# A change to a kernel

A Trainium2 kernel in raw Bass. Each change is traced through the code before it is run; then its result is given, and at the end why.

## The inputs

From the reference program:

~~~python
D_MODEL = 1024
BATCH = 1
SEQ = 512
DEPTH = 1
HEAD_DIM = 64
D_MIX = D_MODEL
D_ATTN = D_MIX // 2
D_SGU = D_MIX - D_ATTN
N_ATTN_HEADS = D_ATTN // HEAD_DIM
N_SGU_GROUPS = D_SGU // HEAD_DIM
SGU_GROUP_DIM = D_SGU // N_SGU_GROUPS
D_IN_PROJ = 3 * D_ATTN + 2 * D_SGU
DILATED_BRANCHES = ((128, 1), (512, 4), (2048, 16))
SGU_CHUNK = 128
D_FF = 4 * D_MODEL
N_REL_BUCKETS = 32
REL_MAX_DISTANCE = 1024
RMS_EPS = 1e-6
LN_EPS = 1e-5
NEG_INF = -1e30
DEPTH_2 = 2
CHUNK = 64
EPS = 1e-6
D_CONV = D_MODEL // 2
N_CONV_GROUPS = 4
CONV_WIDTH = 31
D_POOL = D_MODEL // 2
POOL_WINDOWS = (2, 4, 8, 16)
N_POOL_GROUPS = len(POOL_WINDOWS)
POOL_GROUP = D_POOL // N_POOL_GROUPS
HG_HEADS = 8
HG_DK = D_MODEL // HG_HEADS
HG_DV = HG_DK
D_HG = HG_HEADS * HG_DK
D_FF_2 = -(-8 * D_MODEL // (3 * 256)) * 256
N_EVEN = (DEPTH_2 + 1) // 2
N_ODD = DEPTH_2 // 2
_drawn_inputs = setup_inputs
def setup_inputs(seed=0):
    out = dict(first_inputs(seed))
    for name, value in second_inputs(seed + 1).items():
        if name != "x":
            out[name + "_2"] = value
    return out
def setup_inputs(seed=0):
    import zlib
    import numpy as np
    out = dict(_drawn_inputs(seed))
    spreads = {}
    factors = {'sgu_ln_b': 4.551,
     'cp_dw_b_2': 8.0,
     'cp_ln_g_2': 3.489,
     'cp_ln_b_2': 8.0,
     'cp_pool_scale_2': 2.801,
     'hg_gn_g_2': 3.664}
    for name, (base, spread) in spreads.items():
        noise = np.random.default_rng([zlib.crc32(name.encode()), seed]).standard_normal(out[name].shape)
        drawn = base * np.exp(spread * noise) if base else spread * noise
        out[name] = __import__('jax').numpy.asarray(drawn.astype(out[name].dtype))
    for name, factor in factors.items():
        out[name] = (out[name] * factor).astype(out[name].dtype)
    return out
~~~

## The kernel

This version passes the check below. Parts that the changes do not touch are left out, as marked.

~~~python
import math
from contextlib import ExitStack
import numpy as np
import concourse.bass as bass
from concourse import mybir
ALU = mybir.AluOpType
ACT = mybir.ActivationFunctionType
F32 = mybir.dt.float32
F32R = mybir.dt.float32r
I32 = mybir.dt.int32
P = 128
SEQ = 512
D = 1024
KT = D // P
# ... lines 15 to 66 left out
for _name, _n in VECTORS:
    COL[_name] = sum(n for _, n in VECTORS[:len(COL)])
N_VEC = sum(n for _, n in VECTORS)
# ... lines 70 to 91 left out
    def before(self, name, tag, turn=0):
# ... lines 93 to 132 left out
def build(nc, x, w, vec, sgu_w, sgu_b, rel_bias, dw_w, pool_w, ident_c, onehot_c, lnmult_c,
          poolinv_c, mask_c, diag_c, shifted_c, fold_c, scratch, phased, out):
    banks = bank_plan()
    nth, before = banks.nth, banks.before
    with ExitStack() as ctx:
# ... lines 138 to 141 left out
        ident = sb("ident", [P, P])
# ... lines 143 to 150 left out
        h_hi = sb("h_hi", [P, KT, SEQ], F32R)
        h_lo = sb("h_lo", [P, KT, SEQ], F32R)
# ... lines 153 to 170 left out
        m_hi = sb("m_hi", [P, KT, SEQ], F32R)
        m_lo = sb("m_lo", [P, KT, SEQ], F32R)
# ... lines 173 to 263 left out
        ps = ctx.enter_context(nc.psum_tensor("ps", [P, 8, 512], F32))
# ... lines 265 to 292 left out
        hi_ready = sem("hi_ready")
        lo_ready = sem("lo_ready")
# ... lines 295 to 414 left out
        def _(sp):
            for t in range(TT):
                sp.dma_start(xin[:, t, :], x[t * P:(t + 1) * P, :]).then_inc(x_in[t], 16)
                if t == 0:
                    sp.dma_start(ident[:, :], ident_c).then_inc(gains_in, 16)
# ... lines 420 to 537 left out
        def _(pool):
# ... lines 539 to 593 left out
            for j in range(4):
                pool.wait_ge(pout_hi, j + 1)
                pool.tensor_tensor(m_lo[:, 4 + j, :], pout[:, j, :], m_hi[:, 4 + j, :].bitcast(F32), ALU.subtract)\
# ... lines 597 to 614 left out
        def _(act):
# ... lines 616 to 648 left out
            def h_parts(n, i, ready, name, off=0, units={}):
                for k in range(KT):
# ... lines 651 to 654 left out
                    act.activation(h_hi[:, k, :], xT[:, k, :], ACT.Copy, scale=vecs[:, c:c + 1]).then_inc(hi_ready, 1)
                    square(i, k, xT[:, k, :])
            def h_parts_late_squares(n, i, name, first):
                squares = {0: (0,), 1: (1,), 4: (2,), 5: (3,), 6: (4, 5), 7: (6, 7)}
                for k in range(KT):
# ... lines 660 to 662 left out
                    if k == 0:
                        act.wait_ge(x_half, n)
                        act.activation(h_hi[:, 0, first_cols], xT[:, 0, first_cols], ACT.Copy, scale=vecs[:, c:c + 1])
                    cols = slice(0, SEQ) if k else second_cols
                    act.wait_ge(x_ready, KT * (n - 1) + k + 1)
                    act.activation(h_hi[:, k, cols], xT[:, k, cols], ACT.Copy, scale=vecs[:, c:c + 1]).then_inc(hi_ready, 1)
# ... lines 669 to 692 left out
            def first_hi(k):
                act.wait_ge(h32_ready, k + 1)
                act.activation(h_hi[:, k, :], bank("start", ("tmp", k % 2)), ACT.Copy).then_inc(hi_ready, 1)
# ... lines 696 to 750 left out
            def pair_high(p):
                act.wait_ge(filled[7], nth("att", "o", p))
                act.activation(tile_of(m_hi, p), bank("att", "o"), ACT.Copy).then_inc(o_hi, 1)
            def attend(p, u_count, units, before_it, following=None):
# ... lines 755 to 783 left out
                act.activation(tile_of(m_hi, 4 + p), ug[:, :], ACT.Copy).then_inc(sg_hi, 1)
# ... lines 785 to 834 left out
            def ffn_up(j0, g, turn_of_bank, par, turn=0, per=0, begin=0, middle=None):
# ... lines 836 to 840 left out
                for m in range(4):
                    act.wait_ge(drained[banks.bank(stage, ("m", m))], nth(stage, ("m", m), turn_of_bank))
                    act.activation(m_hi[:, 4 * par + m, :], relu[:, m % 2, :], ACT.Square).then_inc(hid_hi, 1)
# ... lines 844 to 914 left out
            def pool_out(j):
# ... lines 916 to 921 left out
                act.activation(m_hi[:, 4 + j, :], pout[:, j, :], ACT.Copy).then_inc(pout_hi, 1)
# ... lines 923 to 943 left out
            for j in range(4):
# ... lines 945 to 949 left out
                act.activation(m_hi[:, j, :], csq[:, j, :], ACT.Copy).then_inc(cs_hi, 1)
# ... lines 951 to 954 left out
            def glu(layer):
                first, stage = U_GLU[layer], f"glu{layer}"
                done = 2 * GLU_GROUPS * layer
                def up(j0, g, par, turn, per, middle=None, begin=0):
# ... lines 959 to 965 left out
                    for i in range(2):
                        act.wait_ge(ghid_ready, g * 2 + (done + i + 1))
                        act.activation(m_hi[:, 2 * par + i, :], ghid[:, i, :], ACT.Copy).then_inc(ghid_hi, 1)
# ... lines 969 to 1007 left out
            def head_out(n):
                act.wait_ge(ho_ready, n + 1)
                act.activation(tile_of(m_hi, n), ho[:, :], ACT.Copy).then_inc(ho_hi, 1)
# ... lines 1011 to 1067 left out
            h_parts(5, 7, out_done_is("hgout"), "norm_ffn_g_2", KT, {5: (U_GLU[1], 0)})
            glu(1)
            for k in range(KT):
                glu_x(1)(k)
                square(8, k, xT[:, k, :])
                c = COL["final_g_2"] + k
                act.activation(yT[:, k, :], xT[:, k, :], ACT.Copy, scale=vecs[:, c:c + 1]).then_inc(y_ready, 1)
            act.wait_ge(filled[3], nth("end", "sum"))
            act.activation(yrs[:, :], bank("end", "sum")[:, 0:TT], ACT.Ln, bias=eps6[:, :], scale=1.0 / D)\
                .then_inc(drained[3], 1)
            act.wait_ge(drained[3], nth("end", "sum"))
            act.activation(yrs[:, :], yrs[:, :], ACT.Exp, scale=-0.5).then_inc(yrs_ready, 1)
            act.wait_ge(yrs_ready, 1)
            for t, h in OUT_ORDER[0::2]:
                b = banks.bank("end", ("y", t, h))
                act.wait_ge(filled[b], nth("end", ("y", t, h)))
                act.activation(otok[:, t, h * D // 2:(h + 1) * D // 2], ps[:, b, :], ACT.Copy, scale=yrs[:, t:t + 1])\
                    .then_inc(drained[b], 1)
        @block.tensor
        def _(pe):
            def unit(first, j, xh, xl, kts, stage, tags, starts, stops, turn=0, per=0, order=(0, 1, 2, 3), use=None,
                     wait_tile=None, by_tile=None, part=slice(0, 8), begun=None):
                use = turn if use is None else use
                by_tile = stops if by_tile is None else by_tile
                u = first + j
                s = u % RING
                pe.wait_ge(unit_lo, turn * per + (u + 1))
                begun = part.start > 0 if begun is None else begun
                tiles = [(a, m) for m in order for a in range(2)] if by_tile else [(a, m) for a in range(2) for m in order]
                for a, m in tiles[part]:
                    if wait_tile and m == order[0]:
                        wait_tile(a)
                    b = banks.bank(stage, tags[m])
                    if starts and a == 0:
                        pe.wait_ge(drained[b], before(stage, tags[m], use))
                    for i, (wt, xt) in enumerate(((wlo, xh), (whi, xl), (whi, xh))):
                        last = stops and a == 1 and i == 2
                        mm = pe.matmul(ps[:, b, :], wt[:, s, a, m * P:(m + 1) * P], xt[:, kts[a], :],
                                       start=starts and a == 0 and i == 0, stop=last)
                        if not begun:
                            mm.then_inc(unit_begun, 1)
                            begun = True
                        if last:
                            mm.then_inc(filled[b], 1)
            def unit_high_first(first, j, kts, stage, tags, n, order):
                u = first + j
                s = u % RING
                pe.wait_ge(unit_lo, u + 1)
                for a in range(2):
                    pe.wait_ge(hi_ready, KT * n + kts[a] + 1)
                    for m in order:
                        b = banks.bank(stage, tags[m])
                        if j == 0 and a == 0:
                            pe.wait_ge(drained[b], before(stage, tags[m]))
                        for i, wt in enumerate((wlo, whi)):
                            mm = pe.matmul(ps[:, b, :], wt[:, s, a, m * P:(m + 1) * P], h_hi[:, kts[a], :],
                                           start=j == 0 and a == 0 and i == 0, stop=False)
                            if m == order[0] and a == 0 and i == 0:
                                mm.then_inc(unit_begun, 1)
                    pe.wait_ge(lo_ready, KT * (n - 1) + kts[a] + 1)
                    for m in order:
                        b = banks.bank(stage, tags[m])
                        last = j == 3 and a == 1
                        mm = pe.matmul(ps[:, b, :], whi[:, s, a, m * P:(m + 1) * P], h_lo[:, kts[a], :],
                                       start=False, stop=last)
                        if last:
                            mm.then_inc(filled[b], 1)
            def group(first, j0, stage, tags, turn=0, per=0, order=(0, 1, 2, 3), use=None, n=None, between=None,
                      halfway=None, half=3):
                for j in range(4):
                    def tile(a, j=j):
                        k = 2 * j + a
                        if n == 0:
                            pe.wait_ge(h32_lo, k + 1)
                        else:
                            pe.wait_ge(lo_ready, KT * (n - 1) + k + 1)
                    for part in (slice(0, 4), slice(4, 8)) if j == half and halfway else (slice(0, 8),):
                        unit(first, j0 + j, h_hi, h_lo, (2 * j, 2 * j + 1), stage, tags, j == 0, j == 3, turn, per, order,
                             use, tile if n is not None else None, j == 3 and n is None, part)
                        if halfway and part.stop == 4:
# ... lines 1148 to 1156 stand in the diff
                if i == 1:
                    pe.wait_ge(sq_used, KT * i - 1)
                    pe.matmul(ps[:, b, :], ones[:, :], ss[:, :], start=True, stop=False)
                    pe.wait_ge(sq_ready, KT * i)
                    pe.matmul(ps[:, b, :], ones[:, :], sq[:, 1, :], start=False, stop=True).then_inc(filled[b], 1)
                elif i == 3:
                    pe.wait_ge(sq_used, KT * i - 2)
                    pe.matmul(ps[:, b, :], ones[:, :], ss[:, :], start=True, stop=False)
                    pe.wait_ge(sq_ready, KT * i - 1)
                    pe.matmul(ps[:, b, :], ones[:, :], sq[:, 0, :], start=False, stop=False)
                    pe.wait_ge(sq_ready, KT * i)
                    pe.matmul(ps[:, b, :], ones[:, :], sq[:, 1, :], start=False, stop=True).then_inc(filled[b], 1)
                elif i >= 5:
                    pe.wait_ge(round_ones_set, 1)
                    pe.wait_ge(ss_top_ready, i - 4)
                    pe.matmul(ps[:, b, :], round_ones[:, :], ss_parts[:, 0, :], start=True, stop=False)
                    pe.wait_ge(ss_rest_ready, i - 4)
                    pe.matmul(ps[:, b, :], round_ones[:, :], ss_parts[:, 1, :], start=False, stop=True).then_inc(filled[b], 1)
                else:
                    pe.wait_ge(sq_used, KT * i)
                    pe.matmul(ps[:, b, :], ones[:, :], ss[:, :], start=True, stop=True).then_inc(filled[b], 1)
            up_tags = [("m", m) for m in range(4)]
            pe.wait_ge(set_up, 1)
            for _ in range(8):
                pe.matmul(ps[:, 0, 0:P], ones[:, :], ones[:, :], start=True, stop=True)
            pe.wait_ge(gains_in, 16 * 2)
            pe.transpose(bank("start", "vec")[:, 0:N_VEC], vrows[:, :], ident[0:N_VEC, 0:N_VEC]).then_inc(filled[4], 1)
            def x_turned(t, tiles):
                for k in tiles:
                    if t == 0:
                        pe.wait_ge(drained[k], before("start", ("x", k)))
                    mm = pe.transpose(ps[:, k, t * P:(t + 1) * P], xin[:, t, k * P:(k + 1) * P], ident[:, :])
                    if t == TT - 1:
                        mm.then_inc(filled[k], 1)
            early = (4, 0, 5, 6, 1, 2, 3)
            pe.wait_ge(x_in[0], 16)
            x_turned(0, early)
            for t in range(1, TT):
                pe.wait_ge(x_in[t], 16)
                x_turned(t, early)
            pe.wait_ge(drained[4], before("start", "rs"))
            for t in range(TT):
                pe.wait_ge(xdiag_ready, t + 1)
                mm = pe.matmul(ps[:, 4, t * P:(t + 1) * P], ones[:, :], xdiag[:, t, :], start=True, stop=True)
            mm.then_inc(filled[4], 1)
            def unit_high_part_first(j):
                s = (U_ZV + j) % RING
                pe.wait_ge(unit_hi, U_ZV + j + 1)
                for a in range(2):
                    k = 2 * j + a
                    pe.wait_ge(hi_ready, k + 1)
                    for m in range(4):
                        if j == 0 and a == 0:
                            pe.wait_ge(drained[m], before("zv", ("m", m)))
                        mm = pe.matmul(ps[:, m, :], whi[:, s, a, m * P:(m + 1) * P], h_hi[:, k, :],
                                       start=j == 0 and a == 0, stop=False)
                        if a == 0 and m == 0:
                            mm.then_inc(unit_begun, 1)
                    pe.wait_ge(h32_lo, k + 1)
                    for m in range(4):
                        pe.matmul(ps[:, m, :], whi[:, s, a, m * P:(m + 1) * P], h_lo[:, k, :], start=False, stop=False)
                    pe.wait_ge(unit_lo, U_ZV + j + 1)
                    for m in range(4):
                        last = j == 3 and a == 1
                        mm = pe.matmul(ps[:, m, :], wlo[:, s, a, m * P:(m + 1) * P], h_hi[:, k, :], start=False, stop=last)
                        if last:
                            mm.then_inc(filled[m], 1)
            pe.wait_ge(rel_in, 16 * 3)
            for i in range(2):
                mm = pe.matmul(bank("start", "rel")[32 * i:32 * i + N_HEADS, :], relb[:, 0:N_HEADS], onehot[:, i * 512:(i + 1) * 512],
                               start=True, stop=True)
            mm.then_inc(filled[7], 1)
            unit_high_part_first(0)
            for t in range(TT):
                x_turned(t, (7,))
            for j in range(1, 4):
                unit_high_part_first(j)
            pe.wait_ge(small_in, 16 * 2)
            pe.wait_ge(drained[5], before("small", "taps"))
            pe.transpose(bank("small", "taps")[:, 0:4 * TAPS], trows[:, :], ident[0:4 * TAPS, 0:4 * TAPS])\
                .then_inc(filled[5], 1)
            for i in range(2):
                pe.wait_ge(drained[4 + i], before("small", f"ws{i}"))
                for g in range(4):
                    mm = pe.transpose(ps[:, 4 + i, g * P:(g + 1) * P], wsin[:, 4 * i + g, :], ident[:, :])
# ... lines 1242 to 1252 left out
            for j in range(4):
                pe.wait_ge(drained[4 + j], before("sgu", ("vt", j)))
                pe.wait_ge(sgu_y, j + 1)
                for t in range(TT):
                    mm = pe.transpose(ps[:, 4 + j, t * P:(t + 1) * P], gv[:, j, t * P:(t + 1) * P], ident[:, :])
# ... lines 1258 to 1275 left out
                    pe.wait_ge(k_zero, 2)
                    pe.wait_ge(qk_lo, p * 4 + (2 * e + 2))
                pe.wait_ge(drained[b], before("att", ("s", i), p))
                pe.matmul(ps[:, b, :], q_parts[:, e, cols], k_lo[:, e, :], start=True, stop=False)
                pe.matmul(ps[:, b, :], q_parts[:, e, cols], k_his[:, e, :], start=False, stop=True).then_inc(filled[b], 1)
            def values_turned(p):
                pe.wait_ge(drained[2], nth("qkv0", ("m", 2)) + p)
                pe.wait_ge(drained[6], before("att", "vtok", p))
                for t in range(TT):
                    mm = pe.transpose(ps[:, 6, t * P:(t + 1) * P], vT[:, t * P:(t + 1) * P], ident[:, :])
                mm.then_inc(filled[6], 1)
            def values(p):
                pe.wait_ge(drained[6], nth("att", ("t", 6), p))
                pe.wait_ge(drained[7], before("att", "o", p))
                for k in range(TT):
                    for e in range(2):
                        mm = pe.matmul(ps[own_rows(e), 7, :], vtok[:, k * P + HEAD_DIM * e:k * P + HEAD_DIM * (e + 1)],
                                       probT[:, e, k, :], start=k == 0, stop=k == TT - 1)
                mm.then_inc(filled[7], 1)
            def attend(p, piece, before_it, following=None,
                       cuts=(0, 2, 4, 6, 8, 10, 12, 14, 16, 18, 20, 22, 24, 28, 30, 32)):
                def dense(n):
                    lo, hi = cuts[n], cuts[n + 1]
                    for j in range(4):
                        part = slice(max(lo - 8 * j, 0), min(hi - 8 * j, 8))
                        if part.start < part.stop:
                            piece(j, part)
                def turn(i):
                    b, s = 6 + i % 2, banks.bank("att", ("s", i))
                    pe.wait_ge(drained[s], nth("att", ("s", i), p))
                    pe.wait_ge(drained[b], before("att", ("t", i), p))
                    for k in range(TT):
                        mm = pe.transpose(ps[:, b, k * P:(k + 1) * P], prob[:, i % 2, k * P:(k + 1) * P], ident[:, :])
                    mm.then_inc(filled[b], 1)
                if before_it is not None:
                    values(before_it)
                values_turned(p)
                dense(0)
                for i in range(6):
                    scores(i + 2, p)
                    dense(1 + 2 * i)
                    turn(i)
                    if i < 5:
                        dense(2 + 2 * i)
                dense(12)
                turn(6)
                dense(13)
                turn(7)
                if following is not None:
                    scores(0, following)
                dense(14)
                if following is not None:
                    scores(1, following)
            def head_units(j0, j, part, turn=0, per=0):
                unit(U_QKV + j0, j, h_hi, h_lo, (2 * j, 2 * j + 1), "qkv", up_tags, j == 0, j == 3, turn, per,
                     use=turn + (j0 // 4 - 1), part=part)
            order = ((4, 5), (0, 1), (6, 7), (2, 3))
            def out_unit(first, stage, j, part=slice(0, 8), wait_tile=None, by_tile=None):
                h = j // 4
                unit(first, j, m_hi, m_lo, order[j % 4], stage, [("h", h, m) for m in range(4)], j % 4 == 0, j % 4 == 3,
                     part=part, wait_tile=wait_tile, by_tile=by_tile)
            def wout_early(j, part):
                if j == 0:
                    pe.wait_ge(sg_lo, 2)
                if j == 1:
                    pe.wait_ge(drained[7], nth("att", "o", 1))
                if j == 2:
                    pe.wait_ge(sg_lo, 4)
                out_unit(U_WOUT, "wout", j, part)
            scores(0, 0)
            scores(1, 0)
            mixes()
            attend(0, lambda j, part: head_units(4, j, part), None, 1)
            with pe.Fori(0, PAIRS - 2) as r:
                attend(r + 1, lambda j, part: head_units(8, j, part, r, 4), r, r + 2)
            attend(PAIRS - 1, wout_early, PAIRS - 2, None, (0, 2, 4, 5, 7, 8, 10, 11, 13, 14, 15, 16, 17, 20, 21, 24))
            values(PAIRS - 1)
            out_unit(U_WOUT, "wout", 3, wait_tile=lambda a: pe.wait_ge(drained[7], nth("att", "o", PAIRS - 2 + a)),
                     by_tile=False)
            for j in range(4, 8):
# ... lines 1356 to 1362 stand in the diff
                for j in range(4):
                    h, i = j // 2, j % 2
                    def tile(a):
                        pe.wait_ge(hid_lo, g * 4 + (2 * i + a + 1))
                    kt = 4 * par + 2 * i
                    unit(U_FFN, j0 + j, m_hi, m_lo, (kt, kt + 1), "ffndown", [("d", h, m) for m in range(4)],
                         i == 0, i == 1, turn, per, use=g, wait_tile=tile)
            def norm_after(i, last):
                return lambda j: norm_sum(i) if j == last else None
            for j in range(4):
                unit_high_first(U_FFN, j, (2 * j, 2 * j + 1), "ffn0", up_tags, 1, (0, 1, 2, 3))
            norm_sum(2)
            with pe.Fori(0, FFN_GROUPS // 2 - 1) as i:
                ffn_up(4, i * 2, i, 16)
                ffn_down(8, i * 2, 0, i, 16)
                ffn_up(12, i * 2 + 1, i, 16)
                ffn_down(16, i * 2 + 1, 1, i, 16)
            ffn_up(8 * FFN_GROUPS - 12, FFN_GROUPS - 2)
            ffn_down(8 * FFN_GROUPS - 8, FFN_GROUPS - 2, 0)
# ... lines 1382 to 1388 stand in the diff
            group(U_CPIN, 4, "cpin", [("g", 2, m) for m in range(4)])
            group(U_CPIN, 8, "cpin", [("g", 1, m) for m in range(4)], order=(3, 1, 2, 0))
            def pool_product(j):
                b = banks.bank("cpin", ("pool", j))
                pe.wait_ge(drained[b], before("cpin", ("pool", j)))
                pe.wait_ge(pdiff_ready, j + 1)
                pe.matmul(ps[:, b, :], poolw[:, j, :], pdiff[:, j, :], start=True, stop=True).then_inc(filled[b], 1)
            def conv_phases(e):
                b = banks.bank("cpin", ("conv", e))
                pe.wait_ge(drained[b], before("cpin", ("conv", e)))
                pe.wait_ge(phase_in[e], 16)
                for g in range(PHASES):
                    for s in range(SHIFTS):
                        mm = pe.matmul(ps[:, b, g * P:(g + 1) * P], conv_tables[e][:, g * SHIFTS + s, :],
                                       blocks[:, e, g, LAG - s:LAG - s + P], start=s == 0, stop=s == SHIFTS - 1)
                mm.then_inc(filled[b], 1)
            def cpout(j, part=slice(0, 8), begun=None):
                h, kt = CPOUT_ORDER[j]
                def tile(a):
                    pe.wait_ge(cs_lo, kt + a + 1)
                unit(U_CPOUT, j, m_hi, m_lo, (kt, kt + 1), "cpout", [("h", h, m) for m in range(4)], kt == 4, kt == 2,
                     wait_tile=tile if j in (4, 5) else None, by_tile=kt == 2 or j in (2, 3), part=part, begun=begun)
            pe.wait_ge(set_up, 6)
            pe.wait_ge(table_ready, 2 * PHASES)
            conv_phases(0)
            pe.wait_ge(poolw_in, 16)
            for j in range(4):
                pool_product(j)
            conv_phases(1)
            pe.wait_ge(pout_lo, 2)
            cpout(0)
            pe.wait_ge(pout_lo, 4)
            cpout(1, slice(0, 4))
            b = banks.bank("cpin", "mean")
            pe.wait_ge(drained[b], before("cpin", "mean"))
            pe.wait_ge(csum_step, 3)
            pe.matmul(bank("cpin", "mean"), ones[:, :], csum[:, :], start=True, stop=True).then_inc(filled[b], 1)
            cpout(1, slice(4, 8))
            cpout(2, slice(0, 4))
            cpout(3, slice(0, 4), True)
            b = banks.bank("cpin", "var")
            pe.wait_ge(drained[b], before("cpin", "var"))
            pe.wait_ge(csum_step, 6)
            pe.matmul(bank("cpin", "var"), ones[:, :], csum[:, :], start=True, stop=True).then_inc(filled[b], 1)
            cpout(2, slice(4, 8))
            cpout(3, slice(4, 8), False)
            for j in range(4, 8):
                cpout(j)
            def glu(layer, n):
                first, stage = U_GLU[layer], f"glu{layer}"
                done = 2 * GLU_GROUPS * layer
                def up(j0, g, turn, per):
                    group(first, j0, stage, up_tags, turn, per, (0, 2, 1, 3), g)
                def down(j0, g, par, turn, per):
                    for h in range(2):
                        def tile(a):
                            pe.wait_ge(ghid_lo, g * 2 + (done + a + 1))
                        unit(first, j0 + h, m_hi, m_lo, (2 * par, 2 * par + 1), stage,
                             [("d", h, m) for m in range(4)], True, True, turn, per, use=g, wait_tile=tile)
                group(first, 0, stage, up_tags, 0, 0, (0, 2, 1, 3), 0, n, norm_after(5 + 2 * layer, 2))
                with pe.Fori(0, GLU_GROUPS // 2) as i:
                    up(4, i * 2 + 1, i, 12)
                    down(8, i * 2, 0, i, 12)
                    up(10, i * 2 + 2, i, 12)
                    down(14, i * 2 + 1, 1, i, 12)
                down(6 * GLU_GROUPS - 2, GLU_GROUPS - 1, 0, 0, 0)
            glu(0, 3)
            head_order = (1, 3, 0, 2)
            group(U_HGIN, 0, "hgin", up_tags, order=head_order, n=4, between=norm_after(6, 2))
            def head_sum(n, in_parts=True):
                pe.wait_ge(drained[4], before("hg", "sum", n))
                if in_parts:
                    pe.wait_ge(round_ones_set, 1)
                    pe.wait_ge(hsq_top_ready, n + 1)
                    pe.matmul(ps[:, 4, :], round_ones[:, :], hsq_top[:, :], start=True, stop=False)
                    pe.wait_ge(hsq_rest_ready, n + 1)
                    pe.matmul(ps[:, 4, :], round_ones[:, :], hsq_rest[:, :], start=False, stop=True).then_inc(filled[4], 1)
                else:
                    pe.wait_ge(hsq_ready, n + 1)
                    pe.matmul(ps[:, 4, :], ones[:, :], hsq[:, :], start=True, stop=True).then_inc(filled[4], 1)
            def core(n, dense, before_it, between=((4, 6), (6, 9), (9, 12), (12, 15), (15, 17), (17, 19), (19, 21), (21, 23),
# ... lines 1470 to 1477 left out
                for t in range(TT):
                    mm = pe.transpose(ps[:, 5, t * P:(t + 1) * P], iT[:, t * P:(t + 1) * P], ident[:, :])
# ... lines 1480 to 1498 left out
                for t in range(3):
                    mm = pe.transpose(ps[:, 5, t * P:(t + 1) * P], kk[:, t * P:(t + 1) * P], ident[:, :])
# ... lines 1501 to 1506 left out
                for w_ in range(2):
                    mm = pe.transpose(ps[:, 7, w_ * P:(w_ + 1) * P], score[:, w_, 0, :], ident[:, :])
# ... lines 1509 to 1531 left out
            def head_tiles(j0, turn=0, per=0, use=None):
                def piece(j, part):
                    unit(U_HGIN + j0, j, h_hi, h_lo, (2 * j, 2 * j + 1), "hgin", up_tags, j == 0, j == 3, turn, per,
# ... lines 1535 to 1539 left out
            def hgout(j, part=slice(0, 8), order=(0, 1, 2, 3)):
# ... lines 1541 to 1543 left out
                unit(U_HGOUT, j, m_hi, m_lo, (kt, kt + 1), "hgout", [("h", h, m) for m in range(4)], kt == 0, kt == 6,
# ... lines 1545 to 1552 left out
            def out_half(h, t):
                b = banks.bank("end", ("y", t, h))
                pe.wait_ge(drained[b], before("end", ("y", t, h)))
                for k in range(4):
                    pe.wait_ge(y_ready, 4 * h + k + 1)
                    mm = pe.transpose(ps[:, b, k * P:(k + 1) * P], yT[:, 4 * h + k, t * P:(t + 1) * P], ident[:, :])
# ... lines 1559 to 1572 left out
        def _(dve):
# ... lines 1574 to 1580 left out
            def lo_part(n, k, name, off=0):
                dve.wait_ge(hi_ready, KT * n + k + 1)
                dve.scalar_tensor_tensor(out=h_lo[:, k, :], in0=xT[:, k, :], scalar=col(name, off + k),
                                         in1=h_hi[:, k, :].bitcast(F32), op0=ALU.mult, op1=ALU.subtract)\
# ... lines 1585 to 1633 left out
            def token_scales(t):
                dve.wait_ge(xrs_ready, 2 * t + 2)
                dve.tensor_scalar(xdiag[:, t, :], ident[:, :], xrs[:, t:t + 1], None, ALU.mult).then_inc(xdiag_ready, 1)
# ... lines 1637 to 1669 left out
            def first_lo(k):
                dve.wait_ge(hi_ready, k + 1)
                dve.tensor_tensor(h_lo[:, k, :], bank("start", ("tmp", k % 2)), h_hi[:, k, :].bitcast(F32), ALU.subtract)\
# ... lines 1673 to 1755 left out
            def sgu_low(p):
                dve.wait_ge(sg_hi, p + 1)
                dve.tensor_tensor(tile_of(m_lo, 4 + p), ug[:, :], tile_of(m_hi, 4 + p).bitcast(F32), ALU.subtract)\
# ... lines 1759 to 1765 left out
            def pair_low(p):
                dve.wait_ge(o_hi, p + 1)
                dve.tensor_tensor(m_lo[:, p, :], ps[:, 7, :], m_hi[:, p, :].bitcast(F32), ALU.subtract)\
# ... lines 1769 to 1849 left out
            def ffn_up(g, turn_of_bank, par):
# ... lines 1851 to 1856 left out
                def parts(m):
# ... lines 1858 to 1862 left out
                    dve.tensor_tensor(m_lo[:, 4 * par + m, :], hid[:, m % 2, :], m_hi[:, 4 * par + m, :].bitcast(F32),
# ... lines 1864 to 1988 left out
            for j in range(4):
                dve.wait_ge(cs_hi, j + 1)
                dve.tensor_tensor(m_lo[:, j, :], csq[:, j, :], m_hi[:, j, :].bitcast(F32), ALU.subtract).then_inc(cs_lo, 1)
# ... lines 1992 to 1999 left out
            def glu(layer, finish):
# ... lines 2001 to 2003 left out
                def up(g, par):
# ... lines 2005 to 2015 left out
                    for i in range(2):
                        dve.wait_ge(ghid_ready, g * 2 + (done + i + 1))
                        dve.wait_ge(ghid_hi, g * 2 + (done + i + 1))
                        dve.tensor_tensor(m_lo[:, 2 * par + i, :], ghid[:, i, :], m_hi[:, 2 * par + i, :].bitcast(F32),
# ... lines 2020 to 2067 left out
            def head_low(n):
                dve.wait_ge(ho_hi, n + 1)
                dve.tensor_tensor(tile_of(m_lo, n), ho[:, :], tile_of(m_hi, n).bitcast(F32), ALU.subtract).then_inc(ho_lo, 1)
# ... lines 2071 to 2187 left out
def constants():
# ... lines 2189 to 2206 left out
    return {
        "ident": np.eye(P, dtype=np.float32),
# ... lines 2209 to 2217 left out
def kernel(**inputs):
# ... lines 2219 to 2231 left out
    vec = take("in_vectors", np.concatenate([get[name].reshape(-1, P) for name, _ in VECTORS]))
# ... lines 2233 to 2241 left out
    rest += [take("const_" + name, c[name]) for name in ("ident", "onehot", "lnmult", "poolinv", "mask", "diag")]
# ... lines 2243 to 2249 left out
~~~

## The check

Each version is built for the chip and then run in the instruction-level simulator with its race detector on. The run must end, and the outputs must be finite and agree with the reference within bounds. A version can fail by a data race, a semaphore race, a deadlock, NaN or inf, wrong values, a read of memory that it has not written, or a refusal by the build. The simulator fills memory that was never written with NaN and refuses most reads of bytes that still belong to an earlier tile.

## Change 1, to the kernel above

~~~diff
--- before.py
+++ after.py
@@ -1148,9 +1148,11 @@
                             halfway()
                     if between:
                         between(j)
-            def keep_clock(b, n):
-                for _ in range(n):
-                    pe.matmul(ps[:, b, 0:P], ident[:, :], ident[:, :], start=True, stop=True)
+            def keep_clock(b, runs):
+                for columns, n in runs:
+                    for i in range(n):
+                        pe.matmul(ps[:, b, 0:columns], m_hi[:, 4 + i % 4, 0:P], m_lo[:, i % 4, 0:columns],
+                                  start=True, stop=True)
             def norm_sum(i):
                 b = banks.bank(f"norm{i}", "sum")
                 pe.wait_ge(drained[b], before(f"norm{i}", "sum"))
@@ -1356,7 +1358,7 @@
                 out_unit(U_WOUT, "wout", j)
             norm_sum(1)
             pe.wait_ge(drained[3], nth("wout", ("h", 0, 3)))
-            keep_clock(3, 12)
+            keep_clock(3, ((SEQ // 2, 10), (P, 10)))
             def ffn_up(j0, turn_of_bank, turn=0, per=0):
                 group(U_FFN, j0, "ffnup", up_tags, turn, per, use=turn_of_bank)
             def ffn_down(j0, g, par, turn=0, per=0):
@@ -1382,7 +1384,7 @@
             ffn_down(8 * FFN_GROUPS - 4, FFN_GROUPS - 1, 1)
             norm_sum(3)
             pe.wait_ge(drained[1], nth("ffnup", ("m", 1), FFN_GROUPS - 2))
-            keep_clock(1, 12)
+            keep_clock(1, ((3 * SEQ // 4, 8), (SEQ // 2, 6)))
             for j in range(4):
                 unit_high_first(U_CPIN, j, (2 * j, 2 * j + 1), "cpin", [("g", 0, m) for m in range(4)], 2, (3, 1, 2, 0))
             norm_sum(4)
~~~

### Trace

1. The diff, hunk by hunk.
 - Hunk 1: `keep_clock(b, n)` becomes `keep_clock(b, runs)`. The operands change from `ident` to stationary `m_hi[:, 4 + i % 4, 0:P]` and moving `m_lo[:, i % 4, 0:columns]`. The output widens from `ps[:, b, 0:P]` to `ps[:, b, 0:columns]`. No semaphore is touched.
 - Hunk 2: the call on bank 3 becomes 10 matmuls of 256 columns and 10 of 128.
 - Hunk 3: the call on bank 1 becomes 8 matmuls of 384 columns and 6 of 256.

2. Indices and legality. With n = 10, `i % 4` runs 0,1,2,3,0,…,1; with n = 8 it ends at 3, and with n = 6 at 1. The stationary tiles are therefore 4..7 and the moving tiles 0..3, inside KT = 8. Columns 128, 256 and 384 lie inside SEQ = 512. Stationary is [128,128] and moving [128,columns], both F32R in SBUF. `unit` already pairs slices of `m_hi` and `m_lo` as moving operands with F32R-style weights. The output is F32, at most 1536 of the bank's 2048 bytes, and the Trainium skill's PSUM page allows one matmul up to a whole bank. Legal.

3. First call: are `m_hi[4..7]` written? ACT writes `tile_of(m_hi, 4 + p)` and increments `sg_hi`; DVE's `sgu_low` waits `sg_hi` for p + 1. PE waits `sg_lo` at 2 for j = 0 and at 4 for j = 2 in `wout_early`, before `out_unit` reads (4,5) and (6,7). All four tiles have been read by PE before `keep_clock`, so they hold data.

4. First call: are `m_lo[0..3]` written? `pair_low(p)` writes `m_lo[:, p, :]` from `ps[:, 7, :]`. PE waits `drained[7]` at `nth("att", "o", 1)` before reading tiles (0,1), and `nth("att", "o", PAIRS - 2 + a)` for a = 0,1 before (2,3). The increment on `pair_low` is on an omitted line, but those same waits guard `out_unit`'s own reads of exactly these `m_lo` tiles. Later PE instructions sit behind the same waits.

5. Could something overwrite these tiles while the new matmuls read? The next writers are the FFN hidden parts: `m_hi[:, 4 * par + m, :]` and `m_lo[:, 4 * par + m, :]`. For par = 0 that includes `m_lo[0..3]`, a tile newly read here. The relu input is made from the `ffn0` banks, whose `filled` increments come on the last `unit_high_first` matmuls, j = 3, a = 1. Those follow `keep_clock` on PE, and the TensorE page says matmuls start and complete in program order. So the increment implies the reads have finished. For par = 1, `m_hi[4..7]` waits for a later group still. Ordered.

6. First call: bank 3. PE waits `drained[3]` at `nth("wout", ("h", 0, 3))`, so the reader has left the bank. The next use of the bank starts with `start=True` over 512 columns and overwrites. Could the wider columns destroy a norm sum? `norm_sum(1)` fills all 512 columns of its bank; had that been bank 3, the old 128-column write would already have spoiled it. Accumulation bits are cleared by the next `start=True`, so leftovers in columns 128..255 vanish.

7. Second call: sources. The last `ffn_down(..., FFN_GROUPS - 1, 1)` has kt = 4 and 6, with waits `hid_lo` at `g * 4 + (2 * i + a + 1)`, up to 4g + 4. That covers `m_hi[4..7]`. `m_lo[0..3]` come from group FFN_GROUPS - 2, par 0, waited by the preceding `ffn_down`. Both are present.

8. Second call: next writers. `m_hi[:, 4 + j, :]` is written in `pool_out(j)` from `pout`. Its opening lines are left out, but the product is PE's `pool_product`, issued well after `keep_clock`. `m_lo[:, j, :]` is written after `cs_hi`, downstream of PE's mean and var matmuls. GpSimd's `m_lo[:, 4 + j, :]` is not among the tiles read. Each printed writer thus depends on later PE work.

9. Second call: bank 1. The wait is `drained[1]` at `nth("ffnup", ("m", 1), FFN_GROUPS - 2)`, the last up turn since group 0 is `ffn0`. The `norm_sum(3)` argument matches step 6. The next cpin group 0 writes 512 columns with `start` at j = 0, a = 0. Columns 0..383 of debris disappear.

10. Weighing. No added matmul increments a semaphore, so no count shifts and no wait changes. The riskiest new access is the read of `m_lo[0..3]` on bank 3's call against the FFN's first hidden parts; the `filled` increment on the later `ffn0` matmuls, in PE order, closes it. No fault survives, so the forecast is that the version passes with unchanged values.

Verdict before the run: it passes the check (chance of passing: 94 in 100).

### Result

The version passed the check. It also gave the right result on a Trainium2 chip.

## Why change 1 passed

A near version failed with a data race:

~~~text
RaceCondition: Single-core race (core 0)
WRITE(h_lo) without proper synchronization with prior op READ(h_lo) which is PE instruction #1029, but this WRITE is only synchronized with PE instructions through #1020.
Prior Instruction I-4086 :  PE Matmult out=[dt.float32@ps_set+1536:[[4096, 128], [1, 256]]] in=[dt.float32r@h_lo_set:[[4096, 128], [1, 256]], dt.float32r@h_hi_set+2048:[[4096, 128], [1, 128]]] start_tensor_calc=True stop_tensor_calc=True tile_size=(128, 128) tile_position=(0, 0) 
[cut]
~~~

From that version to this one:

~~~diff
--- before.py
+++ after.py
@@ -1152,5 +1152,5 @@
                 for columns, n in runs:
                     for i in range(n):
-                        pe.matmul(ps[:, b, 0:columns], h_hi[:, 4 + i % 4, 0:P], h_lo[:, i % 4, 0:columns],
+                        pe.matmul(ps[:, b, 0:columns], m_hi[:, 4 + i % 4, 0:P], m_lo[:, i % 4, 0:columns],
                                   start=True, stop=True)
             def norm_sum(i):
~~~

The riskiest place is the operand read on PE after `norm_sum(1)`, because `keep_clock` increments no semaphore and its reads are covered only by later PE work.

The near version read `h_hi` and `h_lo` there. In its message, output offset 1536 is 3 * 512, bank 3; 256 columns, `h_lo` tile 0 and `h_hi` offset 2048 (tile 4) match the first call with `i % 4 == 0`. The write is likely `lo_part` for the next norm: DVE waits `hi_ready` and never waits for PE's `keep_clock`. The message says it is ordered only through #1020, while the read is #1029. If #1020 is the `norm_sum(1)` matmul, #1029 fits `i = 8`.

This version reads `m_hi` and `m_lo`. Their next printed writers are the FFN hidden parts: those that write `m_lo` tiles 0 to 3 are fed first from the `ffn0` banks, and those that write `m_hi` tiles 4 to 7 from a later group. Those banks' `mm.then_inc(filled[b], 1)` sits on matmuls in `unit_high_first`, issued after `keep_clock`, and the Trainium skill's TensorE page says matmuls complete in program order. The write therefore follows the read. The deciding rule, that a write must be synchronized with a prior read, comes from the message.

The trace in hindsight. The forecast was right. Step 5 decided it: it found that the next `m_lo` writers depend on `filled` from matmuls issued after `keep_clock`, which is what the near version's `h_lo` lacked. Recounted: offset `i % 4` ends at 1, 3 and 1 for n = 10, 8 and 6; 384 columns are 1536 bytes; `kt` is 4 and 6. Steps 5 and 8 rested in part on left-out lines, the work that makes `relu` and `hid` and the opening of `pool_out`; steps 6 and 9 rested on the left-out bank plan. The pass settles those doubts for the simulator, and the reported chip run gave the right result.

To carry over. When filler matmuls that signal nothing get new operands, find the next writer of each buffer read and check that it waits on a matmul issued after the filler, not only on one issued before it.
